# A change to a kernel

A Trainium2 kernel in Tile for eight cores. Each change is traced through the code before it is run; then its result is given, and at the end why.

## The inputs

From the reference program:

~~~python
D_MODEL = 1024
BATCH = 1
SEQ = 512
DEPTH = 2
CHUNK = 64
POOL_WIDTH = D_MODEL // 2
POOL_WINDOWS = (2, 4, 8, 16)
N_POOL_GROUPS = len(POOL_WINDOWS)
POOL_GROUP = POOL_WIDTH // N_POOL_GROUPS
SB_WIDTH = D_MODEL - POOL_WIDTH
SB_HEAD_DIM = 64
SB_HEADS = SB_WIDTH // SB_HEAD_DIM
Q_BLOCK = 128
IN_WIDTH = POOL_WIDTH + 3 * SB_WIDTH
D_FF = 2816
N_EXPERTS = 8
TOP_K = 2
EXPERT_FF = 2816
MOE_BLOCK = 256
N_DENSE = (DEPTH + 1) // 2
N_MOE = DEPTH // 2
DN_ALPHA = (2 * DEPTH) ** 0.25
DN_BETA = (8 * DEPTH) ** -0.25
LN_EPS = 1e-5
kernel_name = "hymba_pool_stickbreak_deepnorm_moe"
_drawn_inputs = setup_float32
def setup_float32(seed: int = 0) -> dict:
    key = jax.random.key(0)
    ks = jax.random.split(key, 24)
    f32 = jnp.float32
    nrm = lambda k, shape, s: jax.random.normal(k, shape, f32) * s
    x = jax.random.normal(ks[0], (BATCH, SEQ, D_MODEL), f32)
    ln_in_g = 1.0 + nrm(ks[1], (D_MODEL,), 0.02)
    ln_in_b = nrm(ks[2], (D_MODEL,), 0.02)
    w_in = nrm(ks[3], (DEPTH, D_MODEL, IN_WIDTH), D_MODEL ** -0.5)
    w_in = w_in.at[:, :, POOL_WIDTH + 2 * SB_WIDTH:].multiply(DN_BETA)
    pool_w = nrm(ks[4], (DEPTH, N_POOL_GROUPS, POOL_GROUP, POOL_GROUP), POOL_GROUP ** -0.5)
    pool_scale = 1.0 + nrm(ks[5], (DEPTH, POOL_WIDTH), 0.1)
    w_out = nrm(ks[6], (DEPTH, D_MODEL, D_MODEL), D_MODEL ** -0.5) * DN_BETA
    ln1_g = 1.0 + nrm(ks[7], (DEPTH, D_MODEL), 0.02)
    ln1_b = nrm(ks[8], (DEPTH, D_MODEL), 0.02)
    ffn_wg = nrm(ks[9], (N_DENSE, D_MODEL, D_FF), D_MODEL ** -0.5)
    ffn_wu = nrm(ks[10], (N_DENSE, D_MODEL, D_FF), D_MODEL ** -0.5)
    ffn_wd = nrm(ks[11], (N_DENSE, D_FF, D_MODEL), D_FF ** -0.5) * DN_BETA
    moe_router = nrm(ks[12], (N_MOE, D_MODEL, N_EXPERTS), D_MODEL ** -0.5)
    moe_wg = nrm(ks[13], (N_MOE, N_EXPERTS, D_MODEL, EXPERT_FF), D_MODEL ** -0.5)
    moe_wu = nrm(ks[14], (N_MOE, N_EXPERTS, D_MODEL, EXPERT_FF), D_MODEL ** -0.5)
    moe_wd = nrm(ks[15], (N_MOE, N_EXPERTS, EXPERT_FF, D_MODEL), EXPERT_FF ** -0.5) * DN_BETA
    ln2_g = 1.0 + nrm(ks[16], (DEPTH, D_MODEL), 0.02)
    ln2_b = nrm(ks[17], (DEPTH, D_MODEL), 0.02)
    return {"x": x, "ln_in_g": ln_in_g, "ln_in_b": ln_in_b, "w_in": w_in, "pool_w": pool_w,
            "pool_scale": pool_scale, "w_out": w_out, "ln1_g": ln1_g, "ln1_b": ln1_b,
            "ffn_wg": ffn_wg, "ffn_wu": ffn_wu, "ffn_wd": ffn_wd, "moe_router": moe_router,
            "moe_wg": moe_wg, "moe_wu": moe_wu, "moe_wd": moe_wd, "ln2_g": ln2_g, "ln2_b": ln2_b}
def setup_float32(seed=0):
    import zlib
    import numpy as np
    out = dict(_drawn_inputs(seed))
    spreads = {}
    factors = {}
    for name, (base, spread) in spreads.items():
        noise = np.random.default_rng([zlib.crc32(name.encode()), seed]).standard_normal(out[name].shape)
        drawn = base * np.exp(spread * noise) if base else spread * noise
        out[name] = __import__('jax').numpy.asarray(drawn.astype(out[name].dtype))
    for name, factor in factors.items():
        out[name] = (out[name] * factor).astype(out[name].dtype)
    return out
def setup_inputs():
    return {k: jnp.asarray(v).astype(jnp.bfloat16) for k, v in setup_float32(0).items()}
~~~

## The kernel

This version passes the check below. Parts that the changes do not touch are left out, as marked.

~~~python
import math
import contextlib
import numpy as np
import ml_dtypes
from concourse import mybir
import concourse.bass as bass
BF = mybir.dt.bfloat16
F32 = mybir.dt.float32
ACT = mybir.ActivationFunctionType
OP = mybir.AluOpType
AX = mybir.AxisListType
G = [list(range(8))]
SHARD = ("core_a", "core_b", "hbm")
ALPHA = math.sqrt(2.0)
EPS = 1e-5
C = 160
NEG = -1.0e30
bf16 = ml_dtypes.bfloat16
def input_shard_spec():
    return {
        "w_out": (None, None, SHARD),
        "ffn_wg": (None, None, SHARD),
        "ffn_wu": (None, None, SHARD),
        "ffn_wd": (None, None, SHARD),
        "moe_wg": (None, SHARD, None, None),
        "moe_wu": (None, SHARD, None, None),
        "moe_wd": (None, SHARD, None, None),
    }
def shared_consts():
    i = np.arange(128)
    ident = np.eye(128)
# ... lines 32 to 34 left out
    ones = np.ones((128, 128))
    ustrict = np.where(i[:, None] < i[None, :], 1.0, 0.0)
    iota = np.broadcast_to(np.arange(C), (128, C))
    rep = np.concatenate([np.arange(128)] + [np.arange(128, C)] * 4)
    iota2 = np.broadcast_to(rep, (128, rep.size))
    rep = np.zeros((128, 256))
    rep[2:4, 0:128] = 1.0
    rep[4, 128:256] = 1.0
    return np.concatenate([ident, negm, negu, negones, ones, ustrict, iota, iota2, rep], axis=1).astype(bf16)
def core_consts():
    i = np.arange(128)
    out = []
# ... lines 47 to 61 left out
        out.append(np.concatenate([b0, b1, boff, sel.reshape(128, 256), oneh], axis=1))
    return np.stack(out).astype(bf16)
def kernel(tc, ins, outs):
    nc = tc.nc
    V, S, P, T, SY = nc.vector, nc.scalar, nc.gpsimd, nc.tensor, nc.sync
    with contextlib.ExitStack() as es:
        cst = es.enter_context(tc.sbuf_pool(name="cst", bufs=1))
# ... lines 69 to 71 left out
        wk = wkes.enter_context(tc.sbuf_pool(name="wk", bufs=2))
        aes = contextlib.ExitStack()
        ap_ = aes.enter_context(tc.sbuf_pool(name="early", bufs=1, side="right"))
        exB = aes.enter_context(tc.sbuf_pool(name="exB", bufs=4, side="right"))
        ps = es.enter_context(tc.psum_pool(name="ps", bufs=8))
        pid = nc.partition_id()
        def bank(shape=(128, 512), dt=F32):
            return ps.tile(list(shape), dt, name="bank", tag="bank")
        def e8(shape, nm):
            return exA.tile(list(shape), BF, name=nm, tag="e8")
        def g8(shape, nm):
            return exB.tile(list(shape), BF, name=nm, tag="g8")
        def after(inst, on, sync=True):
            cls = mybir.DependencyClass.Sync if sync else mybir.DependencyClass.NoSync
            tc.add_manual_dep(inst.ins, on.ins.name, mybir.DependencyInfo(cls, mybir.DependencyReason.DATA), reason="paced")
# ... lines 87 to 90 left out
        NSC, NCC = sc_np.shape[1], cc_np.shape[2]
        xt = g8((128, 4, 1024), "xt")
        vrows = ap_.tile([72, 128], BF, name="vrows")
        def rows(ap):
            return ap.rearrange("(k p) -> k p", p=128)
        for t in range(4):
            (SY if t % 2 == 0 else S).dma_start(out=xt[:, t, :], in_=ins["x"][0, t * 128:(t + 1) * 128, :])
        shc = cst.tile([128, NSC], BF, name="shc")
        SY.dma_start(out=shc[:], in_=sc_d[:, :])
        SY.dma_start(out=vrows[0:8, :], in_=rows(ins["ln_in_g"][:]))
        SY.dma_start(out=vrows[8:16, :], in_=rows(ins["ln_in_b"][:]))
        ident = shc[:, 0:128]
# ... lines 103 to 105 left out
        ones = shc[:, 512:640]
# ... lines 107 to 112 left out
        wqk, wuv = [], []
        for l in range(2):
            wqk.append(ap_.tile([128, 8, 128], BF, name=f"wqk{l}"))
            wuv.append(ap_.tile([128, 8, 128], BF, name=f"wuv{l}"))
        def load_win(l):
            a, b = wqk[l], wuv[l]
            SY.dma_start(out=a[:, :, 0:64], in_=w_in_v[l, :, :, bass.ds(pid * 64 + 512, 64)])
            SY.dma_start(out=a[:, :, 64:128], in_=w_in_v[l, :, :, bass.ds(pid * 64 + 1024, 64)])
            SY.dma_start(out=b[:, :, 0:64], in_=w_in_v[l, :, :, bass.ds(pid * 64, 64)])
            SY.dma_start(out=b[:, :, 64:128], in_=w_in_v[l, :, :, bass.ds(pid * 64 + 1536, 64)])
        load_win(0)
        crc = cst.tile([128, NCC], BF, name="crc")
        SY.dma_start(out=crc[:], in_=cc_d[bass.ds(pid, 1), :, :].rearrange("o p f -> p (o f)"))
# ... lines 126 to 130 left out
        weffP, weffH = [], []
        for l in range(2):
            weffP.append(ap_.tile([64, 8, 137], BF, name=f"weffP{l}"))
            weffH.append(ap_.tile([64, 8, 137], BF, name=f"weffH{l}"))
        stage = {}
        def load_wout(l):
            po = ap_.tile([128, 4, 128], BF, name=f"po{l}")
            pp = ap_.tile([128, 4, 128], BF, name=f"pp{l}")
            SY.dma_start(out=pp[:], in_=ins["pool_w"][l].rearrange("g c d -> c g d"))
            SY.dma_start(out=po[:], in_=ins["w_out"][l, 0:512, :].rearrange("(g p) c -> p g c", p=128))
            SY.dma_start(out=weffH[l][:, :, 0:128], in_=ins["w_out"][l, 512:1024, :].rearrange("(r p) c -> p r c", p=64))
            stage[l] = (po, pp)
        SY.dma_start(out=vrows[16:32, :], in_=rows(ins["ln1_g"][:, :].flatten()))
        SY.dma_start(out=vrows[32:48, :], in_=rows(ins["ln1_b"][:, :].flatten()))
        SY.dma_start(out=vrows[48:56, :], in_=rows(ins["ln2_g"][0, :]))
        SY.dma_start(out=vrows[56:64, :], in_=rows(ins["ln2_b"][0, :]))
        SY.dma_start(out=vrows[64:72, :], in_=rows(ins["pool_scale"][:, :].flatten()))
        load_wout(0)
        wg0 = ap_.tile([128, 8, 352], BF, name="wg0")
        wu0 = ap_.tile([128, 8, 352], BF, name="wu0")
        wd0 = ap_.tile([128, 3, 8, 128], BF, name="wd0")
        SY.dma_start(out=wg0[:], in_=ins["ffn_wg"][0].rearrange("(k p) f -> p k f", p=128))
        SY.dma_start(out=wu0[:], in_=ins["ffn_wu"][0].rearrange("(k p) f -> p k f", p=128))
# ... lines 154 to 156 left out
        rt = ap_.tile([128, 8, 8], BF, name="rt")
        SY.dma_start(out=rt[:], in_=ins["moe_router"][0].rearrange("(k p) e -> p k e", p=128))
        MT = [(0, 128), (128, 128), (256, 96)]
        for m, (o, n) in enumerate(MT):
            SY.dma_start(out=wd0[0:n, m, :, :], in_=wd_v[o:o + n, :, :])
        wg = [cst.tile([128, 2816], BF, name=f"wg_{k}") for k in range(8)]
        wu = [cst.tile([128, 2816], BF, name=f"wu_{k}") for k in range(5)]
        chunks = []
        for half in range(2):
            for k in range(8):
                chunks.append((wg, "moe_wg", k, half))
                if k < 5:
                    chunks.append((wu, "moe_wu", k, half))
        def load_expert(n, on):
            for _ in range(n):
                if not chunks:
                    return
                w, nm, k, half = chunks.pop(0)
                sl = slice(half * 1408, (half + 1) * 1408)
                i = SY.dma_start(out=w[k][:, sl], in_=ins[nm][0, 0, k * 128:(k + 1) * 128, sl])
                if on is not None:
                    after(i, on)
        S.preload_act_table_set("softplus")
        nh = cst.tile([128, 4], F32, name="nh")
        P.memset(nh[:], -0.5)
        sqj = e8((128, 1024), "sqj")
        for t in range(4):
            mv = wk.tile([128, 2], F32, name="mv")
            ve = wk.tile([128, 1], F32, name="ve")
            if t % 2 == 0:
                stt = wk.tile([128, 2, 6], F32, name="stt")
# ... lines 188 to 197 left out
            rs = wk.tile([128, 1], F32, name="rs")
            P.tensor_tensor(rs[:], ve[:], nh[:, 0:1], OP.pow)
            V.tensor_scalar(xt[:, t, :], xt[:, t, :], mv[:, 0:1], rs[:], OP.subtract, OP.mult)
        vT0 = cst.tile([128, 16], F32, name="vT0")
        b = bank((128, 16), BF)
        T.transpose(b[:], vrows[0:16, :], ident[0:16, 0:16])
        V.tensor_copy(vT0[:], b[:])
        xT = g8((128, 2, 8, 256), "xT")
        for h in range(2):
            for k in range(8):
                b = bank((128, 256), BF)
                for u in range(2):
                    T.transpose(b[:, u * 128:(u + 1) * 128], xt[:, 2 * h + u, k * 128:(k + 1) * 128], ident)
                if k % 2 == 0:
                    S.activation(xT[:, h, k, :], b[:], ACT.Identity, bias=vT0[:, 8 + k:9 + k], scale=vT0[:, k:k + 1])
                else:
                    V.tensor_scalar(xT[:, h, k, :], b[:], vT0[:, k:k + 1], vT0[:, 8 + k:9 + k], OP.mult, OP.add)
        def send(cc, i, dst, src):
            inc = cc.remote_dma_broadcast_einops(dst, src, remote_sem=cc.sems[i], repeat="R p f -> S p R f")
            cc.wait_inc(cc.sems[i], inc, acquire=[dst])
            return cc.last_trigger
        def mixer(l, src, st, cc, yp, ya):
            qT = wk.tile([64, 512], BF, name="qT", bufs=1)
            kT = wk.tile([64, 512], BF, name="kT", bufs=1)
            uv = wk.tile([128, 4, 128], BF, name="uv", bufs=1)
            ypT = wk.tile([64, 512], BF, name="ypT", bufs=1)
            yT = wk.tile([64, 512], BF, name="yT", bufs=1)
            first = None
            zs, sps = {}, {}
            def proj(h):
                hs = slice(h * 256, (h + 1) * 256)
                b = bank((128, 256))
                for k in range(8):
                    i = T.matmul(b[:], lhsT=wqk[l][:, k, :], rhs=src[:, h, k, :], start=(k == 0), stop=(k == 7 and l == 0))
                if l == 1:
                    T.matmul(b[:], lhsT=corr["qk"][:], rhs=st[h]["rows"][0:2, :], start=False, stop=True)
                    V.scalar_tensor_tensor(qT[:, hs], b[0:64, :], 0.125, st[h]["rep"][0:64, 0, :], OP.mult, OP.mult)
                    V.tensor_tensor(kT[:, hs], b[64:128, :], st[h]["rep"][64:128, 0, :], OP.mult)
                else:
                    S.mul(qT[:, hs], b[0:64, :], 0.125)
                    V.tensor_copy(kT[:, hs], b[64:128, :])
                return i
            def proj_uv(h):
                b = bank((128, 2, 128))
                for u in range(2):
                    for k in range(8):
                        T.matmul(b[:, u, :], lhsT=src[:, h, k, u * 128:(u + 1) * 128], rhs=wuv[l][:, k, :], start=(k == 0 and u == 0), stop=(k == 7 and l == 0), skip_group_check=True)
                    if l == 1:
                        T.matmul(b[:, u, :], lhsT=st[h]["rows"][0:2, u * 128:(u + 1) * 128], rhs=corr["uv"][:], start=False, stop=True, skip_group_check=True)
                        V.tensor_scalar(uv[:, 2 * h + u, :], b[:, u, :], st[h]["rs"][:, u:u + 1], None, OP.mult)
                if l == 0:
                    V.tensor_copy(uv[:, 2 * h:2 * h + 2, :], b[:])
            plan = {0: [[(0, 0, 256, 0), (1, 128, 128, 256)]],
                    1: [[(2, 256, 256, 0), (3, 384, 128, 256)], [(0, 256, 256, 0), (1, 256, 256, 256)]]}
            def scores(h):
                for g, blocks in enumerate(plan[h]):
                    z = bank()
                    n = blocks[-1][3] + blocks[-1][2]
                    for i, c0, nc_, off in blocks:
                        diag = c0 == i * 128
                        T.matmul(z[:, off:off + nc_], lhsT=kT[:, i * 128:(i + 1) * 128], rhs=qT[:, c0:c0 + nc_], start=(off == 0), stop=False, skip_group_check=True)
                        if diag:
                            T.matmul(z[:, off:off + 128], lhsT=ident, rhs=negm, start=False, stop=False, skip_group_check=True)
                    sp = wk.tile([128, 512], BF, name="sp", bufs=3)
                    S.activation(sp[:, 0:n], z[:, 0:n], ACT.Softplus)
                    for i, c0, nc_, off in blocks:
                        zs[h, i] = (z, c0, nc_, off)
                        sps[h, i] = (sp, c0, nc_, off)
            def suffix(h):
                for g, blocks in enumerate(plan[h]):
                    z = zs[h, blocks[0][0]][0]
                    last = 2 * h + 1
                    for i, c0, nc_, off in blocks:
                        for j in range(i, last + 1):
                            sp, d0, m, offj = sps[h, j]
                            T.matmul(z[:, off + d0 - c0:off + nc_], lhsT=negu if j == i else negones, rhs=sp[:, offj:offj + m], start=False, stop=(j == last), skip_group_check=True)
            def attend(h):
                yb = bank((64, 256))
                t0 = h * 256
                for g, blocks in enumerate(plan[h]):
                    n = blocks[-1][3] + blocks[-1][2]
                    z = zs[h, blocks[0][0]][0]
                    at = wk.tile([128, 512], BF, name="at", bufs=2)
                    ex = S.activation(at[:, 0:n], z[:, 0:n], ACT.Exp)
                    for q, (i, c0, nc_, off) in enumerate(blocks):
                        T.matmul(yb[:, c0 - t0:c0 - t0 + nc_], lhsT=uv[:, i, 64:128], rhs=at[:, off:off + nc_], start=(g == 0 and q == 0), stop=(g == len(plan[h]) - 1 and q == len(blocks) - 1), skip_group_check=True)
                V.tensor_copy(yT[:, t0:t0 + 256], yb[:])
                tr = send(cc, 1 + h, ya[:, h], yT[:, t0:t0 + 256])
                return ex, tr
            first = proj(0)
            if l == 1:
# ... lines 289 to 299 left out
            for j in range(4):
                T.matmul(pb[:, j * 128:(j + 1) * 128], lhsT=uv[:, j, 0:64], rhs=band0 if j == 0 else band1, start=(j == 0), stop=(j == 0), skip_group_check=True)
                if j > 0:
                    T.matmul(pb[:, j * 128:(j + 1) * 128], lhsT=uv[:, j - 1, 0:64], rhs=bandx, start=False, stop=True, skip_group_check=True)
            V.tensor_copy(ypT[:], pb[:])
            send(cc, 0, yp[:], ypT[:])
            ex, tr = attend(1)
            return first, ex, tr
        def stats_of(r, h, cc, i, dst):
            sq = wk.tile([128, 256], BF, name="sq")
            V.tensor_tensor(sq[:], r, r, OP.mult)
            b = bank((128, 2, 2))
            for u in range(2):
                for j, s_ in enumerate((r, sq[:])):
                    T.matmul(b[:, u, j:j + 1], lhsT=s_[:, u * 128:(u + 1) * 128], rhs=ones[:, 0:1], start=True, stop=True)
            so = wk.tile([128, 4], F32, name="so")
            V.tensor_scalar(so[:], b[:].rearrange("p u j -> p (u j)"), 1.0 / 1024, None, OP.mult)
            return send(cc, i, dst, so[:])
        def ln_stats(sta, nm, trig):
            s4 = wk.tile([128, 2, 2], F32, name="s4")
            V.tensor_reduce(s4[:].rearrange("p u j -> p (u j)"), sta.rearrange("p s f -> p f s"), AX.X, OP.add)
            c = wk.tile([128, 5, 2], F32, name="c5")
            mu, var = s4[:, :, 0], c[:, 0, :]
            V.tensor_tensor(var, mu, mu, OP.mult)
            V.scalar_tensor_tensor(var, s4[:, :, 1], EPS, var, OP.add, OP.subtract)
            V.tensor_scalar(var, var, EPS, None, OP.max)
            rsk = sml.tile([128, 2], F32, name=f"rsk{nm}")
            after(P.tensor_tensor(rsk[:], var, nh[:, 0:2], OP.pow), trig, sync=False)
            rw = wk.tile([128, 2, 5], BF, name="rw")
            V.tensor_copy(rw[:, :, 0], mu)
            V.tensor_tensor(rw[:, :, 1], var, rsk[:], OP.mult)
            V.tensor_copy(rw[:, :, 2], rsk[:])
            V.tensor_tensor(rw[:, :, 3], rsk[:], rw[:, :, 2], OP.subtract)
            V.tensor_tensor(rw[:, :, 4], mu, rsk[:], OP.mult)
            b = bank((5, 256))
            for u in range(2):
                T.matmul(b[:, u * 128:(u + 1) * 128], lhsT=rw[:, u, :], rhs=ident, start=True, stop=True)
            rowst = sml.tile([5, 256], BF, name=f"rows{nm}")
            V.tensor_copy(rowst[:], b[:])
            b = bank((128, 2, 256))
            T.matmul(b[:, 0, :], lhsT=selrs, rhs=rowst[:], start=True, stop=True)
            T.matmul(b[:, 1, :], lhsT=selmm, rhs=rowst[:], start=True, stop=True)
            rep = wk.tile([128, 2, 256], F32, name="rep", bufs=2)
            S.copy(rep[:], b[:])
            return {"rs": rsk, "rows": rowst, "rep": rep}
        def own_normed(r, st, gi, bi):
            t1 = wk.tile([128, 256], F32, name="t1", bufs=1)
            h = wk.tile([128, 256], BF, name="hown", bufs=3)
            V.tensor_tensor(t1[:], r, st["rep"][:, 0, :], OP.mult)
            V.tensor_tensor(t1[:], t1[:], st["rep"][:, 1, :], OP.subtract)
            V.tensor_scalar(h[:], t1[:], vowna[:, VI[gi]:VI[gi] + 1], vowna[:, VI[bi]:VI[bi] + 1], OP.mult, OP.add)
            return h
        VI = {"in_g": 0, "in_b": 1, "l1g0": 2, "l1g1": 3, "l1b0": 4, "l1b1": 5, "l2g0": 6, "l2b0": 7}
        corr = {}
        vT = cst.tile([128, 72], BF, name="vT")
        vTf = cst.tile([128, 72], F32, name="vTf")
        b = bank((128, 72), BF)
        T.transpose(b[:], vrows[:], ident[0:72, 0:72])
        V.tensor_copy(vT[:], b[:])
        V.tensor_copy(vTf[:], vT[:])
        vown = cst.tile([128, 8], F32, name="vown")
        V.tensor_copy(vown[:], vTf[:, 0:64].rearrange("p (v k) -> p v k", k=8)[:, :, bass.ds(pid, 1)].rearrange("p v o -> p (v o)"))
        vowna = cst.tile([128, 8], F32, name="vowna")
        V.tensor_scalar(vowna[:], vown[:], ALPHA, None, OP.mult)
        def vcol(nm, k, f=False):
            c = VI[nm] * 8 + k
            return (vTf if f else vT)[:, c:c + 1]
        def fold_pool(l):
            po, pp = stage[l]
            b = bank((128, 4, 128), BF)
            for g in range(4):
                T.transpose(b[:, g, :], pp[:, g, :], ident)
            ppT = wk.tile([128, 4, 128], BF, name="ppT", tag="ppT", bufs=1)
            for g in range(4):
                V.tensor_scalar(ppT[:, g, :], b[:, g, :], vTf[:, 64 + l * 4 + g:65 + l * 4 + g], None, OP.mult)
            for q in range(2):
                b = bank((64, 4, 128))
                for i in range(4):
                    g, o = divmod(4 * q + i, 2)
                    T.matmul(b[:, i, :], lhsT=ppT[:, g, o * 64:(o + 1) * 64], rhs=po[:, g, :], start=True, stop=True)
                V.tensor_copy(weffP[l][:, 4 * q:4 * q + 4, 0:128], b[:])
        fold_pool(0)
        def gb_cols(nm, gn, bn):
            t = cst.tile([128, 8, 2], BF, name=nm)
            V.tensor_scalar(t[:, :, 0], vT[:, VI[gn] * 8:VI[gn] * 8 + 8], -1.0, None, OP.mult)
            V.tensor_copy(t[:, :, 1], vT[:, VI[bn] * 8:VI[bn] * 8 + 8])
            return t
        def correction(nm, w, gbc, n):
            b = bank((2, 352))
            for k in range(8):
                T.matmul(b[:, 0:n], lhsT=gbc[:, k, :], rhs=w[:, k, :], start=(k == 0), stop=(k == 7))
            c = cst.tile([2, n], BF, name=f"cr{nm}")
            V.tensor_copy(c[:], b[:, 0:n])
            corr[nm] = c
        yp = e8((64, 8, 512), "yp")
        ya = e8((64, 2, 8, 256), "ya")
        ra = e8((128, 2, 8, 256), "ra")
        sta = [sml.tile([128, 8, 4], F32, name=f"sta{h}", bufs=1) for h in range(2)]
        r0 = [sml.tile([128, 256], BF, name=f"r0{h}", bufs=1) for h in range(2)]
        with tc.collective(replica_groups=G, shared_outs=[yp[:], ya[:], ra[:], sta[0][:], sta[1][:]], sems=7) as cc:
            _, ex0, _ = mixer(0, xT, None, cc, yp, ya)
            after(S.preload_act_table_set("silu_and_others"), ex0, sync=False)
            pre = []
            for h in range(2):
                q = wk.tile([128, 256], BF, name="pre")
                V.tensor_scalar(q[:], xT[:, h, bass.ds(pid, 1), :].rearrange("p o f -> p (o f)"), vowna[:, 2:3], None, OP.mult)
                pre.append(q)
            gb1 = gb_cols("gb1", "l1g0", "l1b0")
            correction("g", wg0, gb1, 352)
            correction("u", wu0, gb1, 352)
            wob = []
            for h in range(2):
                b = bank((128, 256))
                for r in range(8):
                    T.matmul(b[:], lhsT=weffP[0][:, r, 0:128], rhs=yp[:, r, h * 256:(h + 1) * 256], start=(r == 0), stop=False)
                wob.append(b)
            for h in range(2):
                b = wob[h]
                for r in range(8):
                    T.matmul(b[:], lhsT=weffH[0][:, r, 0:128], rhs=ya[:, h, r, :], start=False, stop=(r == 7))
                rg_ = wk.tile([128, 256], BF, name="rsc")
                V.scalar_tensor_tensor(rg_[:], b[:], vown[:, 2:3], pre[h][:], OP.mult, OP.add)
                send(cc, 3 + 2 * h, ra[:, h], rg_[:])
                V.scalar_tensor_tensor(r0[h][:], xT[:, h, bass.ds(pid, 1), :].rearrange("p o f -> p (o f)"), ALPHA, b[:], OP.mult, OP.add)
                trst = stats_of(r0[h][:], h, cc, 4 + 2 * h, sta[h][:])
        gt = [g8((128, 2, 8, 256), f"gt{m}") for m in range(3)]
        rb_ = g8((128, 2, 8, 256), "rb")
        stb = [sml.tile([128, 8, 4], F32, name=f"stb{h}", bufs=1) for h in range(2)]
        r1 = [sml.tile([128, 256], BF, name=f"r1{h}", bufs=1) for h in range(2)]
        with tc.collective(replica_groups=G, shared_outs=[gt[0][:], gt[1][:], gt[2][:], rb_[:], stb[0][:], stb[1][:]], sems=10) as cc:
            lst = []
            for h in range(2):
                bs = []
                for m, (o, n) in enumerate(MT):
                    b = bank((128, 2, 256))
                    for i, wt in enumerate((wg0, wu0)):
                        for k in range(8):
                            T.matmul(b[0:n, i, :], lhsT=wt[:, k, o:o + n], rhs=ra[:, h, k, :], start=(k == 0 and i == 0), stop=False, skip_group_check=True)
                    bs.append(b)
                    if m == 0:
                        lst.append(ln_stats(sta[h][:], f"a{h}", trst))
                for m, (o, n) in enumerate(MT):
                    b = bs[m]
                    for i, cn in enumerate(("g", "u")):
                        T.matmul(b[0:n, i, :], lhsT=corr[cn][:, o:o + n], rhs=lst[h]["rows"][0:2, :], start=False, stop=True, skip_group_check=True)
                    tg = wk.tile([128, 2, 256], BF, name="tg")
                    V.tensor_tensor(tg[0:n], b[0:n], lst[h]["rep"][0:n, 0:1, :].broadcast_to([n, 2, 256]), OP.mult)
                    sg = wk.tile([128, 256], BF, name="sg")
                    si = S.activation(sg[0:n, :], tg[0:n, 0, :], ACT.Silu)
                    G_ = wk.tile([128, 256], BF, name="G")
                    V.tensor_tensor(G_[0:n, :], sg[0:n, :], tg[0:n, 1, :], OP.mult)
                    tr = send(cc, 3 * h + m, gt[m][0:n, h], G_[0:n, :])
                    load_expert((2, 1, 2)[m], tr)
            pre = S.preload_act_table_set("softplus")
            after(pre, si, sync=False)
            for h in range(2):
                hown = own_normed(r0[h][:], lst[h], "l1g0", "l1b0")
                b = bank((128, 256))
                for m, (o, n) in enumerate(MT):
                    for r in range(8):
                        T.matmul(b[:], lhsT=wd0[0:n, m, r, :], rhs=gt[m][0:n, h, r, :], start=(m == 0 and r == 0), stop=(m == 2 and r == 7))
                hg = wk.tile([128, 256], BF, name="pre")
                V.tensor_scalar(hg[:], hown[:], vown[:, 6:7], None, OP.mult)
                rg_ = wk.tile([128, 256], BF, name="rsc")
                V.scalar_tensor_tensor(rg_[:], b[:], vown[:, 6:7], hg[:], OP.mult, OP.add)
                send(cc, 6 + 2 * h, rb_[:, h], rg_[:])
                V.tensor_tensor(r1[h][:], b[:], hown[:], OP.add)
                trst = stats_of(r1[h][:], h, cc, 7 + 2 * h, stb[h][:])
        gb2 = gb_cols("gb2", "l2g0", "l2b0")
        correction("qk", wqk[1], gb2, 128)
        correction("uv", wuv[1], gb2, 128)
        fold_pool(1)
        rg = ap_.tile([128, 8, 8], BF, name="rg")
        rbt = ap_.tile([128, 8, 8], BF, name="rbt")
        for k in range(8):
            V.tensor_scalar(rg[:, k, :], rt[:, k, :], vcol("l1g1", k, True), None, OP.mult)
            V.tensor_scalar(rbt[:, k, :], rt[:, k, :], vcol("l1b1", k, True), None, OP.mult)
        gbR = cst.tile([128, 2, 8], F32, name="gbR")
        for i, src in enumerate((rg, rbt)):
            b = bank((128, 8))
            for k in range(8):
                T.matmul(b[:], lhsT=ones, rhs=src[:, k, :], start=(k == 0), stop=(k == 7))
            V.tensor_copy(gbR[:, i, :], b[:])
        idR = cst.tile([128, 137], BF, name="idR")
        V.tensor_copy(idR[:, 0:128], ident)
        V.tensor_copy(idR[:, 128:136], rg[:, bass.ds(pid, 1), :].rearrange("p o e -> p (o e)"))
        V.memset(idR[:, 136:137], 1.0)
        for w in (weffP[1], weffH[1]):
            b = bank((128, 8, 64), BF)
            for r in range(8):
                T.transpose(b[:, r, :], w[:, r, 0:128], ident[0:64, 0:64])
            wT = wk.tile([128, 8, 64], BF, name="wT", tag="ppT", bufs=1)
            V.tensor_copy(wT[:], b[:])
            b = bank((64, 8, 16))
            for r in range(8):
                T.matmul(b[:, r, 0:9], lhsT=wT[:, r, :], rhs=idR[:, 128:137], start=True, stop=True)
            V.tensor_copy(w[:, :, 128:137], b[:, :, 0:9])
        yp = e8((64, 8, 512), "yp")
        ya = e8((64, 2, 8, 256), "ya")
        rM = e8((128, 2, 8, 256), "rM")
        stM = [sml.tile([128, 8, 20], F32, name=f"stM{h}", bufs=1) for h in range(2)]
        with tc.collective(replica_groups=G, shared_outs=[yp[:], ya[:], rM[:], stM[0][:], stM[1][:]], sems=7) as cc:
            lst = [ln_stats(stb[h][:], f"b{h}", trst) for h in range(2)]
            f1, ex1, tr = mixer(1, rb_, lst, cc, yp, ya)
            load_expert(5, f1)
            pre = S.preload_act_table_set("silu_and_others")
            after(pre, ex1, sync=False)
            wob = []
            for h in range(2):
                hown = own_normed(r1[h][:], lst[h], "l2g0", "l2b0")
                b = bank((128, 2, 137))
                for u in range(2):
                    t = 2 * h + u
                    for r in range(8):
                        T.matmul(b[:, u, :], lhsT=yp[:, r, t * 128:(t + 1) * 128], rhs=weffP[1][:, r, :], start=(r == 0 and u == 0), stop=False, skip_group_check=True)
                    T.matmul(b[:, u, :], lhsT=hown[:, u * 128:(u + 1) * 128], rhs=idR[:], start=False, stop=False, skip_group_check=True)
                wob.append(b)
            for h in range(2):
                b = wob[h]
                for u in range(2):
                    for r in range(8):
                        T.matmul(b[:, u, :], lhsT=ya[:, h, r, u * 128:(u + 1) * 128], rhs=weffH[1][:, r, :], start=False, stop=(r == 7), skip_group_check=True)
                rtm = wk.tile([128, 2, 128], BF, name="rtm")
                sto = wk.tile([128, 2, 10], F32, name="sto")
                junk = wk.tile([128, 128], BF, name="junk")
                V.tensor_copy(rtm[:], b[:, :, 0:128])
                for u in range(2):
                    S.activation(junk[:], b[:, u, 0:128], ACT.Square, accum_out=sto[:, u, 9:10])
                V.tensor_copy(sto[:, :, 0:9], b[:, :, 128:137])
                send(cc, 3 + 2 * h, rM[:, h], rtm[:].rearrange("p t f -> p (t f)"))
                send(cc, 4 + 2 * h, stM[h][:], sto[:].rearrange("p t f -> p (t f)"))
        aes.close()
        late = es.enter_context(tc.sbuf_pool(name="late", bufs=1, side="right", reuse_waits="tile"))
        wu += [late.tile([128, 2816], BF, name=f"wu_{k}") for k in range(5, 8)]
        chunks[:] = [(wu, "moe_wu", k, 0) for k in range(5, 8)] + [c for c in chunks if c[3] == 0] + [(wu, "moe_wu", k, 1) for k in range(5, 8)] + [c for c in chunks if c[3] == 1]
        load_expert(32, cc.last_trigger)
        wd = [late.tile([128, 2, 1024], BF, name=f"wd_{k}") for k in range(11)]
        for k in range(11):
            SY.dma_start(out=wd[k][:], in_=ins["moe_wd"][0, 0, k * 256:(k + 1) * 256, :].rearrange("(j p) d -> p j d", p=128))
        gb = late.tile([64, 4, 1024], BF, name="gb")
        for i, nm in enumerate(("ln1_g", "ln1_b", "ln2_g", "ln2_b")):
            SY.dma_start(out=gb[:, i, :], in_=ins[nm][1:2, :].broadcast_to([64, 1024]))
        st = sml.tile([128, 4, 10], F32, name="st", bufs=1)
        for h in range(2):
            V.tensor_reduce(st[:, 2 * h:2 * h + 2, :].rearrange("p t f -> p (t f)"), stM[h][:].rearrange("p s f -> p f s"), AX.X, OP.add)
        wkes.close()
        mo = es.enter_context(tc.sbuf_pool(name="mo", bufs=1, reuse_waits="tile"))
        mu = mo.tile([128, 4], F32, name="mu4", bufs=1)
        V.tensor_scalar(mu[:], st[:, :, 8], 1.0 / 1024, None, OP.mult)
        va = mo.tile([128, 4], F32, name="va4", bufs=1)
        V.tensor_tensor(va[:], mu[:], mu[:], OP.mult)
        V.scalar_tensor_tensor(va[:], st[:, :, 9], 1.0 / 1024, va[:], OP.mult, OP.subtract)
        V.tensor_scalar(va[:], va[:], 0.0, EPS, OP.max, OP.add)
        rs = mo.tile([128, 4], F32, name="rs4", bufs=1)
# ... lines 554 to 557 left out
        lg = mo.tile([128, 4, 8], F32, name="lg", bufs=1)
        tm = mo.tile([128, 4, 8], F32, name="tm", bufs=1)
        def bt(ap):
            return ap.unsqueeze(2).broadcast_to([128, 4, 8])
        def be(ap):
            return ap.unsqueeze(1).broadcast_to([128, 4, 8])
        V.tensor_tensor(tm[:], bt(mu[:]), be(gbR[:, 0, :]), OP.mult)
        V.tensor_tensor(lg[:], st[:, :, 0:8], tm[:], OP.subtract)
        V.tensor_tensor(lg[:], lg[:], bt(rs[:]), OP.mult)
        V.tensor_tensor(lg[:], lg[:], be(gbR[:, 1, :]), OP.add)
        m8 = mo.tile([128, 4, 8], F32, name="m8", bufs=1)
        for t in range(4):
            V.max(m8[:, t, :], lg[:, t, :])
        lo = mo.tile([128, 4], F32, name="lo", bufs=1)
        V.tensor_tensor(tm[:], lg[:], be(oneh), OP.mult)
        V.tensor_reduce(lo[:], tm[:], AX.X, OP.add)
        msk = mo.tile([128, 4], F32, name="msk", bufs=1)
        V.tensor_tensor(msk[:], lo[:], m8[:, :, 1], OP.is_ge)
        d2 = mo.tile([128, 4], F32, name="d2", bufs=1)
        V.tensor_tensor(d2[:], m8[:, :, 1], m8[:, :, 0], OP.add)
        V.scalar_tensor_tensor(d2[:], lo[:], 2.0, d2[:], OP.mult, OP.subtract)
        gate = mo.tile([128, 4], F32, name="gate", bufs=1)
        S.activation(gate[:], d2[:], ACT.Tanh, scale=0.5)
        V.tensor_scalar(gate[:], gate[:], 0.5, 0.5, OP.mult, OP.add)
        mb = mo.tile([128, 2, 4], BF, name="mb2", bufs=1)
# ... lines 583 to 586 left out
        b = bank((128, 4))
        T.matmul(b[:], lhsT=ustrict, rhs=mb[:, 0, :], start=True, stop=False)
        T.matmul(b[:], lhsT=ones, rhs=mb[:, 1, :], start=False, stop=True)
        pos = mo.tile([128, 4], F32, name="pos", bufs=1)
        V.scalar_tensor_tensor(pos[:], b[:], 1.0, msk[:], OP.add, OP.mult)
        V.tensor_scalar(pos[:], pos[:], -1.0, None, OP.add)
        Pm = mo.tile([128, 4, C], BF, name="Pm", bufs=1)
        Pg = mo.tile([128, 4, 256], BF, name="Pg", bufs=1)
# ... lines 595 to 598 left out
        hs = mo.tile([128, 8, C], BF, name="hs", bufs=1)
        for k in range(8):
# ... lines 601 to 603 left out
            if k % 2 == 0:
                S.activation(hs[:, k, :], b[:], ACT.Identity, bias=vcol("l1b1", k, True), scale=vcol("l1g1", k, True))
            else:
                V.tensor_scalar(hs[:, k, :], b[:], vcol("l1g1", k, True), vcol("l1b1", k, True), OP.mult, OP.add)
        GE = mo.tile([128, 22, C], BF, name="GE", bufs=1)
        for j in range(22):
# ... lines 610 to 613 left out
            sg = mo.tile([128, C], BF, name="sge", bufs=3)
            S.activation(sg[:], b[:, 0, :], ACT.Silu)
            V.tensor_tensor(GE[:, j, :], b[:, 1, :], sg[:], OP.mult)
        PT = mo.tile([128, 2, 4, 128], BF, name="PT", bufs=1)
# ... lines 618 to 622 left out
        hr = mo.tile([64, 1024], BF, name="hr", bufs=1)
        for h in range(2):
# ... lines 625 to 627 left out
            tmp = mo.tile([64, 512], BF, name="tmpr")
# ... lines 629 to 631 left out
        stt = mo.tile([64, 2, 6], F32, name="sttf", bufs=1)
        fin_b = []
        for h in range(2):
# ... lines 635 to 640 left out
            ysb = mo.tile([128, 2, 512], BF, name="ysb")
            S.copy(ysb[:, 0, :], y0[:])
            V.tensor_copy(ysb[:, 1, :], y1[:])
            sc = mo.tile([128, 4, 512], BF, name="sc")
# ... lines 645 to 653 left out
            with tc.collective(replica_groups=G, shared_outs=[rc[:]], sems=1) as cc:
                inc = cc.remote_dma_broadcast_einops(rc[:], sc[:], remote_sem=cc.sems[0], rearrange="R (S p) t d -> S (t p) R d", sizes={"p": 16})
                cc.wait_inc(cc.sems[0], inc, acquire=[rc[:]])
            f = bank((64, 512))
            for r in range(8):
# ... lines 659 to 662 left out
        mv = mo.tile([64, 2], F32, name="mvf", bufs=1)
        V.bn_aggr(mv[:], stt[:].rearrange("p a b -> p (a b)"))
        ve = mo.tile([64, 1], F32, name="vef", bufs=1)
        V.tensor_scalar(ve[:], mv[:, 1:2], EPS, None, OP.add)
        rsf = mo.tile([64, 1], F32, name="rsf", bufs=1)
        P.tensor_tensor(rsf[:], ve[:], nh[0:64, 0:1], OP.pow)
        fin = mo.tile([64, 1024], BF, name="fin", bufs=1)
# ... lines 670 to 681 left out
~~~

## The check

Each version is built for the chip and then run in the instruction-level simulator with its race detector on. The run must end, and the outputs must be finite and agree with the reference within bounds. A version can fail by a data race, a semaphore race, a deadlock, NaN or inf, wrong values, a read of memory that it has not written, or a refusal by the build. The simulator fills memory that was never written with NaN and refuses most reads of bytes that still belong to an earlier tile. Tile gives a tile its slot at its first write; tiles of one tag take their slots in the order in which the code first writes them, while other ready work may be reordered; a deadlock over slots is found when the kernel is built. The race detector takes semaphore waits and drains, with what follows from them, as order. Queue order serves between TensorE's matmuls and transposes, except in the row-tile case below; on another engine it does not order a compute instruction's write after an earlier compute instruction's read, whatever the distance. It also counts as data races, when nothing orders them, two engines on one PSUM bank and 32-partition quadrant, reads included; two matmuls from different row tiles of one tiling mode into one bank and quadrant; and two Pool instructions in which different Q7 cores both read or both write the same 16 partitions, the cores being counted from each operand's start partition. A wait on an engine's compute instruction covers its earlier compute instructions. Most reads of SBUF or PSUM bytes last written under another tensor's name are refused, padding included.

## Change 1, to the kernel above

~~~diff
--- before.py
+++ after.py
@@ -230,7 +230,7 @@
                 for k in range(8):
                     i = T.matmul(b[:], lhsT=wqk[l][:, k, :], rhs=src[:, h, k, :], start=(k == 0), stop=(k == 7 and l == 0))
                 if l == 1:
-                    T.matmul(b[:], lhsT=corr["qk"][:], rhs=st[h]["rows"][0:2, :], start=False, stop=True)
+                    T.matmul(b[:], lhsT=corr["qkuv"][:, 0, :], rhs=st[h]["rows"][0:2, :], start=False, stop=True)
                     V.scalar_tensor_tensor(qT[:, hs], b[0:64, :], 0.125, st[h]["rep"][0:64, 0, :], OP.mult, OP.mult)
                     V.tensor_tensor(kT[:, hs], b[64:128, :], st[h]["rep"][64:128, 0, :], OP.mult)
                 else:
@@ -243,7 +243,7 @@
                     for k in range(8):
                         T.matmul(b[:, u, :], lhsT=src[:, h, k, u * 128:(u + 1) * 128], rhs=wuv[l][:, k, :], start=(k == 0 and u == 0), stop=(k == 7 and l == 0), skip_group_check=True)
                     if l == 1:
-                        T.matmul(b[:, u, :], lhsT=st[h]["rows"][0:2, u * 128:(u + 1) * 128], rhs=corr["uv"][:], start=False, stop=True, skip_group_check=True)
+                        T.matmul(b[:, u, :], lhsT=st[h]["rows"][0:2, u * 128:(u + 1) * 128], rhs=corr["qkuv"][:, 1, :], start=False, stop=True, skip_group_check=True)
                         V.tensor_scalar(uv[:, 2 * h + u, :], b[:, u, :], st[h]["rs"][:, u:u + 1], None, OP.mult)
                 if l == 0:
                     V.tensor_copy(uv[:, 2 * h:2 * h + 2, :], b[:])
@@ -384,12 +384,21 @@
             V.tensor_scalar(t[:, :, 0], vT[:, VI[gn] * 8:VI[gn] * 8 + 8], -1.0, None, OP.mult)
             V.tensor_copy(t[:, :, 1], vT[:, VI[bn] * 8:VI[bn] * 8 + 8])
             return t
-        def correction(nm, w, gbc, n):
-            b = bank((2, 352))
-            for k in range(8):
-                T.matmul(b[:, 0:n], lhsT=gbc[:, k, :], rhs=w[:, k, :], start=(k == 0), stop=(k == 7))
-            c = cst.tile([2, n], BF, name=f"cr{nm}")
-            V.tensor_copy(c[:], b[:, 0:n])
+        def correction(nm, ws, gbc, n):
+            tiles = [(i, o, min(128, n - o)) for i in range(len(ws)) for o in range(0, n, 128)]
+            b = bank((128, len(tiles), 2))
+            for q, (i, o, m) in enumerate(tiles):
+                for k in range(8):
+                    T.matmul(b[0:m, q, :], lhsT=ws[i][:, k, o:o + m], rhs=gbc[:, k, :], start=(q == 0 and k == 0), stop=(k == 7), skip_group_check=True)
+            col = wk.tile([128, 6, 2], BF, name="ccol")
+            V.tensor_copy(col[:, 0:len(tiles), :], b[:])
+            c = cst.tile([2, len(ws), n], BF, name=f"cr{nm}")
+            for i in range(len(ws)):
+                b = bank((2, n))
+                for q, (j, o, m) in enumerate(tiles):
+                    if j == i:
+                        T.matmul(b[:, o:o + m], lhsT=col[0:m, q, :], rhs=ident[0:m, 0:m], start=True, stop=True)
+                V.tensor_copy(c[:, i, :], b[:])
             corr[nm] = c
         yp = e8((64, 8, 512), "yp")
         ya = e8((64, 2, 8, 256), "ya")
@@ -404,9 +413,6 @@
                 q = wk.tile([128, 256], BF, name="pre")
                 V.tensor_scalar(q[:], xT[:, h, bass.ds(pid, 1), :].rearrange("p o f -> p (o f)"), vowna[:, 2:3], None, OP.mult)
                 pre.append(q)
-            gb1 = gb_cols("gb1", "l1g0", "l1b0")
-            correction("g", wg0, gb1, 352)
-            correction("u", wu0, gb1, 352)
             wob = []
             for h in range(2):
                 b = bank((128, 256))
@@ -422,34 +428,79 @@
                 send(cc, 3 + 2 * h, ra[:, h], rg_[:])
                 V.scalar_tensor_tensor(r0[h][:], xT[:, h, bass.ds(pid, 1), :].rearrange("p o f -> p (o f)"), ALPHA, b[:], OP.mult, OP.add)
                 trst = stats_of(r0[h][:], h, cc, 4 + 2 * h, sta[h][:])
+        gb1 = gb_cols("gb1", "l1g0", "l1b0")
+        correction("gu", (wg0, wu0), gb1, 352)
+        load_expert(4, trst)
+        def prepare_layer1():
+            gb2 = gb_cols("gb2", "l2g0", "l2b0")
+            correction("qkuv", (wqk[1], wuv[1]), gb2, 128)
+            fold_pool(1)
+            rg = ap_.tile([128, 8, 8], BF, name="rg")
+            rbt = ap_.tile([128, 8, 8], BF, name="rbt")
+            V.tensor_tensor(rg[:], rt[:], vT[:, 24:32].unsqueeze(2).broadcast_to([128, 8, 8]), OP.mult)
+            V.tensor_tensor(rbt[:], rt[:], vT[:, 40:48].unsqueeze(2).broadcast_to([128, 8, 8]), OP.mult)
+            gbR = cst.tile([128, 2, 8], F32, name="gbR")
+            for i, src in enumerate((rg, rbt)):
+                b = bank((128, 8))
+                for k in range(8):
+                    T.matmul(b[:], lhsT=ones, rhs=src[:, k, :], start=(k == 0), stop=(k == 7))
+                V.tensor_copy(gbR[:, i, :], b[:])
+            idR = cst.tile([128, 137], BF, name="idR")
+            V.tensor_copy(idR[:, 0:128], ident)
+            V.tensor_copy(idR[:, 128:136], rg[:, bass.ds(pid, 1), :].rearrange("p o e -> p (o e)"))
+            V.memset(idR[:, 136:137], 1.0)
+            for w in (weffP[1], weffH[1]):
+                b = bank((128, 8, 64), BF)
+                for r in range(8):
+                    T.transpose(b[:, r, :], w[:, r, 0:128], ident[0:64, 0:64])
+                wT = wk.tile([128, 8, 64], BF, name="wT", tag="ppT", bufs=1)
+                V.tensor_copy(wT[:], b[:])
+                b = bank((64, 8, 16))
+                for r in range(8):
+                    T.matmul(b[:, r, 0:9], lhsT=wT[:, r, :], rhs=idR[:, 128:137], start=True, stop=True)
+                V.tensor_copy(w[:, :, 128:137], b[:, :, 0:9])
+            return gbR, idR
         gt = [g8((128, 2, 8, 256), f"gt{m}") for m in range(3)]
         rb_ = g8((128, 2, 8, 256), "rb")
         stb = [sml.tile([128, 8, 4], F32, name=f"stb{h}", bufs=1) for h in range(2)]
         r1 = [sml.tile([128, 256], BF, name=f"r1{h}", bufs=1) for h in range(2)]
         with tc.collective(replica_groups=G, shared_outs=[gt[0][:], gt[1][:], gt[2][:], rb_[:], stb[0][:], stb[1][:]], sems=10) as cc:
-            lst = []
-            for h in range(2):
-                bs = []
-                for m, (o, n) in enumerate(MT):
-                    b = bank((128, 2, 256))
-                    for i, wt in enumerate((wg0, wu0)):
-                        for k in range(8):
-                            T.matmul(b[0:n, i, :], lhsT=wt[:, k, o:o + n], rhs=ra[:, h, k, :], start=(k == 0 and i == 0), stop=False, skip_group_check=True)
-                    bs.append(b)
-                    if m == 0:
-                        lst.append(ln_stats(sta[h][:], f"a{h}", trst))
-                for m, (o, n) in enumerate(MT):
-                    b = bs[m]
-                    for i, cn in enumerate(("g", "u")):
-                        T.matmul(b[0:n, i, :], lhsT=corr[cn][:, o:o + n], rhs=lst[h]["rows"][0:2, :], start=False, stop=True, skip_group_check=True)
-                    tg = wk.tile([128, 2, 256], BF, name="tg")
-                    V.tensor_tensor(tg[0:n], b[0:n], lst[h]["rep"][0:n, 0:1, :].broadcast_to([n, 2, 256]), OP.mult)
-                    sg = wk.tile([128, 256], BF, name="sg")
-                    si = S.activation(sg[0:n, :], tg[0:n, 0, :], ACT.Silu)
-                    G_ = wk.tile([128, 256], BF, name="G")
-                    V.tensor_tensor(G_[0:n, :], sg[0:n, :], tg[0:n, 1, :], OP.mult)
-                    tr = send(cc, 3 * h + m, gt[m][0:n, h], G_[0:n, :])
-                    load_expert((2, 1, 2)[m], tr)
+            lst = [None, None]
+            def ffn_mm(h, m):
+                o, n = MT[m]
+                b = bank((128, 2, 256))
+                for i, wt in enumerate((wg0, wu0)):
+                    for k in range(8):
+                        T.matmul(b[0:n, i, :], lhsT=wt[:, k, o:o + n], rhs=ra[:, h, k, :], start=(k == 0 and i == 0), stop=False, skip_group_check=True)
+                return b
+            def ffn_act(h, m, b):
+                o, n = MT[m]
+                for i in range(2):
+                    T.matmul(b[0:n, i, :], lhsT=corr["gu"][:, i, o:o + n], rhs=lst[h]["rows"][0:2, :], start=False, stop=True, skip_group_check=True)
+                tg = wk.tile([128, 2, 256], BF, name="tg")
+                V.tensor_tensor(tg[0:n], b[0:n], lst[h]["rep"][0:n, 0:1, :].broadcast_to([n, 2, 256]), OP.mult)
+                sg = wk.tile([128, 256], BF, name="sg")
+                si = S.activation(sg[0:n, :], tg[0:n, 0, :], ACT.Silu)
+                G_ = wk.tile([128, 256], BF, name="G")
+                V.tensor_tensor(G_[0:n, :], sg[0:n, :], tg[0:n, 1, :], OP.mult)
+                send(cc, 3 * h + m, gt[m][0:n, h], G_[0:n, :])
+                return si
+            bs = {}
+            bs[0, 0] = ffn_mm(0, 0)
+            lst[0] = ln_stats(sta[0][:], "a0", trst)
+            bs[0, 1] = ffn_mm(0, 1)
+            lst[1] = ln_stats(sta[1][:], "a1", trst)
+            ffn_act(0, 0, bs[0, 0])
+            bs[0, 2] = ffn_mm(0, 2)
+            ffn_act(0, 1, bs[0, 1])
+            bs[1, 0] = ffn_mm(1, 0)
+            ffn_act(0, 2, bs[0, 2])
+            bs[1, 1] = ffn_mm(1, 1)
+            ffn_act(1, 0, bs[1, 0])
+            gbR, idR = prepare_layer1()
+            bs[1, 2] = ffn_mm(1, 2)
+            ffn_act(1, 1, bs[1, 1])
+            si = ffn_act(1, 2, bs[1, 2])
             pre = S.preload_act_table_set("softplus")
             after(pre, si, sync=False)
             for h in range(2):
@@ -465,35 +516,6 @@
                 send(cc, 6 + 2 * h, rb_[:, h], rg_[:])
                 V.tensor_tensor(r1[h][:], b[:], hown[:], OP.add)
                 trst = stats_of(r1[h][:], h, cc, 7 + 2 * h, stb[h][:])
-        gb2 = gb_cols("gb2", "l2g0", "l2b0")
-        correction("qk", wqk[1], gb2, 128)
-        correction("uv", wuv[1], gb2, 128)
-        fold_pool(1)
-        rg = ap_.tile([128, 8, 8], BF, name="rg")
-        rbt = ap_.tile([128, 8, 8], BF, name="rbt")
-        for k in range(8):
-            V.tensor_scalar(rg[:, k, :], rt[:, k, :], vcol("l1g1", k, True), None, OP.mult)
-            V.tensor_scalar(rbt[:, k, :], rt[:, k, :], vcol("l1b1", k, True), None, OP.mult)
-        gbR = cst.tile([128, 2, 8], F32, name="gbR")
-        for i, src in enumerate((rg, rbt)):
-            b = bank((128, 8))
-            for k in range(8):
-                T.matmul(b[:], lhsT=ones, rhs=src[:, k, :], start=(k == 0), stop=(k == 7))
-            V.tensor_copy(gbR[:, i, :], b[:])
-        idR = cst.tile([128, 137], BF, name="idR")
-        V.tensor_copy(idR[:, 0:128], ident)
-        V.tensor_copy(idR[:, 128:136], rg[:, bass.ds(pid, 1), :].rearrange("p o e -> p (o e)"))
-        V.memset(idR[:, 136:137], 1.0)
-        for w in (weffP[1], weffH[1]):
-            b = bank((128, 8, 64), BF)
-            for r in range(8):
-                T.transpose(b[:, r, :], w[:, r, 0:128], ident[0:64, 0:64])
-            wT = wk.tile([128, 8, 64], BF, name="wT", tag="ppT", bufs=1)
-            V.tensor_copy(wT[:], b[:])
-            b = bank((64, 8, 16))
-            for r in range(8):
-                T.matmul(b[:, r, 0:9], lhsT=wT[:, r, :], rhs=idR[:, 128:137], start=True, stop=True)
-            V.tensor_copy(w[:, :, 128:137], b[:, :, 0:9])
         yp = e8((64, 8, 512), "yp")
         ya = e8((64, 2, 8, 256), "ya")
         rM = e8((128, 2, 8, 256), "rM")
@@ -501,7 +523,7 @@
         with tc.collective(replica_groups=G, shared_outs=[yp[:], ya[:], rM[:], stM[0][:], stM[1][:]], sems=7) as cc:
             lst = [ln_stats(stb[h][:], f"b{h}", trst) for h in range(2)]
             f1, ex1, tr = mixer(1, rb_, lst, cc, yp, ya)
-            load_expert(5, f1)
+            load_expert(9, f1)
             pre = S.preload_act_table_set("silu_and_others")
             after(pre, ex1, sync=False)
             wob = []
@@ -527,18 +549,19 @@
                     S.activation(junk[:], b[:, u, 0:128], ACT.Square, accum_out=sto[:, u, 9:10])
                 V.tensor_copy(sto[:, :, 0:9], b[:, :, 128:137])
                 send(cc, 3 + 2 * h, rM[:, h], rtm[:].rearrange("p t f -> p (t f)"))
-                send(cc, 4 + 2 * h, stM[h][:], sto[:].rearrange("p t f -> p (t f)"))
+                trm = send(cc, 4 + 2 * h, stM[h][:], sto[:].rearrange("p t f -> p (t f)"))
         aes.close()
         late = es.enter_context(tc.sbuf_pool(name="late", bufs=1, side="right", reuse_waits="tile"))
         wu += [late.tile([128, 2816], BF, name=f"wu_{k}") for k in range(5, 8)]
         chunks[:] = [(wu, "moe_wu", k, 0) for k in range(5, 8)] + [c for c in chunks if c[3] == 0] + [(wu, "moe_wu", k, 1) for k in range(5, 8)] + [c for c in chunks if c[3] == 1]
-        load_expert(32, cc.last_trigger)
+        load_expert(32, trm)
         wd = [late.tile([128, 2, 1024], BF, name=f"wd_{k}") for k in range(11)]
         for k in range(11):
-            SY.dma_start(out=wd[k][:], in_=ins["moe_wd"][0, 0, k * 256:(k + 1) * 256, :].rearrange("(j p) d -> p j d", p=128))
+            i = SY.dma_start(out=wd[k][:], in_=ins["moe_wd"][0, 0, k * 256:(k + 1) * 256, :].rearrange("(j p) d -> p j d", p=128))
+            after(i, trm)
         gb = late.tile([64, 4, 1024], BF, name="gb")
         for i, nm in enumerate(("ln1_g", "ln1_b", "ln2_g", "ln2_b")):
-            SY.dma_start(out=gb[:, i, :], in_=ins[nm][1:2, :].broadcast_to([64, 1024]))
+            after(SY.dma_start(out=gb[:, i, :], in_=ins[nm][1:2, :].broadcast_to([64, 1024])), trm)
         st = sml.tile([128, 4, 10], F32, name="st", bufs=1)
         for h in range(2):
             V.tensor_reduce(st[:, 2 * h:2 * h + 2, :].rearrange("p t f -> p (t f)"), stM[h][:].rearrange("p s f -> p f s"), AX.X, OP.add)
~~~

### Trace

1. The diff, hunk by hunk.
 - `proj`: the correction operand becomes `corr["qkuv"][:, 0, :]`, `[2, 128]`.
 - `proj_uv`: the correction operand becomes `corr["qkuv"][:, 1, :]`.
 - `correction`: rewritten. Weights become the stationary operand, into a PSUM bank `(128, len(tiles), 2)`; a new `wk` tile `ccol` `[128, 6, 2]`; then a bank `(2, n)` per weight and `cr{nm}` `[2, len(ws), n]` in `cst`.
 - First collective: `gb1` and the corrections move behind it, with `load_expert(4, trst)`.
 - `prepare_layer1`: holds the former code between collectives. `rg` and `rbt` become broadcast `tensor_tensor` products.
 - FFN collective: `ffn_mm` and `ffn_act` are interleaved by hand; `load_expert` calls leave it; `prepare_layer1()` runs inside it.
 - Old layer-1 block removed.
 - `load_expert(9, f1)` replaces 5.
 - The tail loads of `wu`, `wd`, `gb` wait on `trm`.

2. `proj` and `proj_uv`. `c = cst.tile([2, len(ws), n], ...)` with `ws=(wqk[1], wuv[1])` and n=128 gives `[2, 2, 128]`. Index 0 is qk and index 1 is uv, matching the two uses. Both operands start at partition 0 in SBUF, K=2, as `rows[0:2, :]` does. The name `qkuv` is set by `prepare_layer1()` before `mixer(1, ...)`. These hunks close.

3. `correction("gu", (wg0, wu0), gb1, 352)`, run by hand. `tiles` uses `range(0, 352, 128)` = 0, 128, 256 for each of two weights.
 - q=0: (0, 0, 128); q=1: (0, 128, 128); q=2: (0, 256, min(128, 96)=96).
 - q=3: (1, 0, 128); q=4: (1, 128, 128); q=5: (1, 256, 96).

 The bank is `(128, 6, 2)` fp32, 48 bytes per partition, one bank. Each trip writes `b[0:m, q, :]` with 8 matmuls.

4. Is accumulation right under a single `start` at q=0, k=0? That matmul has M=128, so its zero region is the whole bank on all four quadrants; by the Trainium skill (PSUM), only bits are cleared, never data. The later groups use other columns, find clear bits, overwrite at k=0 and add for k=1..7. The sums are right wherever they are written. The operands are legal: `ws[i][:, k, o:o+m]` is stationary with M up to 128, and `gbc[:, k, :]` is a moving operand of two columns.

5. Which bytes of `b` are written in all?
 - q=0,1,3,4: partitions 0 to 127, columns 0-3 and 6-9.
 - q=2: partitions 0 to 95, columns 4 and 5.
 - q=5: partitions 0 to 95, columns 10 and 11.

 Partitions 96 to 127 of columns 4, 5, 10 and 11 get no write. M=96 is exactly three quadrants, so quadrant 3 is not even touched by rounding, and the skill's PSUM page says inactive partitions keep their data anyway. The `start` matmul wrote only columns 0 and 1.

6. Who reads them? `V.tensor_copy(col[:, 0:len(tiles), :], b[:])` takes all 128 partitions and all 6×2 columns. It therefore reads the 32×4 unwritten words. Is there a fill before it? `bank()` only calls `ps.tile`, and no memset stands between it and the copy. The eight `bank` slots have been cycled many times by then (the `xT` transposes alone take 16), so those words are either an earlier tile's data or, where that earlier tile was narrow, never written. Either way the check refuses the read. That the results would go unused, since the next matmul reads `col[0:m, q, :]` with m=96, does not help: the copy itself is the read. By contrast the surrounding code restricts such reads, as in `b[0:n]` with n=96 in the FFN and `b[:, :, 0:9]` of a 16-wide bank.

7. The rest of `correction`. The second stage writes `b[:, o:o+m]` for o=0, 128, 256: all 352 columns, 1408 bytes, within 2 KiB. Each is a lone matmul with `start=True`, so cleared bits harm nothing already finished. K is 128 or 96. `ident[0:96, 0:96]` is proper. For `qkuv`, tiles are two of m=128, so `b` `(128, 2, 2)` is fully written and the copy is complete; only the 352-wide call leaves a hole.

8. Moved corrections. `gb1` reads `vT`, written before the first collective; `wg0` and `wu0` are loaded early. The `ccol` growth is small, 24 bytes each plus padding in two slots. `crgu` at 1408 bytes equals the former two of 704.

9. `load_expert` counts. There are 16 `wg` and 10 `wu` chunks, 26 in all. Now 4 go, then 9, and 13 remain; the rebuild adds 6, making 19, and `load_expert(32, trm)` drains them, returning when empty. `trm` is last assigned at h=1, the last send of that collective. Every chunk is loaded once.

10. FFN order. `lst[0]` is set before `ffn_act(0, 0)`, and `lst[1]` before `ffn_act(1, 0)`. Bank demand: `bs00`, `bs01` and the stats banks at the start; around `prepare_layer1` only `bs[1,1]` stays open, plus transient banks, so eight slots do not run out. `rep` has two slots for two live statistics, both read by `own_normed` later. `sends` use sems `3*h+m`, 0 to 5, once each; the rest are 6 to 9, so ten suffice. `si` is the last Silu, and the softplus preload follows it.

11. `prepare_layer1`. `vT[:, 24:32]` is `VI["l1g1"]`=3 times 8, and 40:48 is `l1b1`=5. `vTf` is a copy of `vT`, so the product is unchanged. Both SBUF inputs start at partition 0. `weffP[1]` columns 0:128 are written by `fold_pool(1)` first, inside the function; `stage[1]` and `weffH[1]` need `load_wout(1)`, among lines left out and used by the earlier version too. `gbR` and `idR` are returned under the same names. No fault appears here. `attend`, `mixer`, `scores`, `core_consts` and `shared_consts` are partly left out, and the finding does not need them.

12. Weighing. The one fault is the full-height `tensor_copy` over `b[:]` in the 352-wide correction, which reads partitions 96 to 127 of columns 4, 5, 10, 11 without a write under that tile. It happens on every schedule and precedes the FFN collective. The forecast is a refused read of unwritten or another tile's bytes.

Verdict before the run: it reads memory that it has not written, or goes out of bounds (chance of passing: 5 in 100).

### Result

The version read memory that it had not written, or went out of bounds.

~~~text
concourse.bass_interp.WorkerFailure: Worker process crashed during simulation: 1 (exit code 1), 2 (exit code 1), 3 (exit code 1), 4 (exit code 1), 5 (exit code 1), 6 (exit code 1), 7 (exit code 1), 8 (exit code 1)
Worker 1 raised RuntimeError: Attempt to read data for psum tensor bank_543 (id: 36) accessed memory that's potentially conflicting with
- bank_277 (line 79, id: 12)
(The other workers' errors are in this exception's `raised`, and on stderr.)
~~~

## Trying a fix

Step 6 of the trace found this fault. In the message, "bank_543 (id: 36)" is the tensor being read, which fits `b[:]` in the 352-wide `correction`, and "bank_277 (line 79, id: 12)" the earlier tile still holding the 32 unwritten partitions. The copy must name written bytes only.

~~~diff
--- before.py
+++ after.py
@@ -392,5 +392,6 @@
                     T.matmul(b[0:m, q, :], lhsT=ws[i][:, k, o:o + m], rhs=gbc[:, k, :], start=(q == 0 and k == 0), stop=(k == 7), skip_group_check=True)
             col = wk.tile([128, 6, 2], BF, name="ccol")
-            V.tensor_copy(col[:, 0:len(tiles), :], b[:])
+            for q, (i, o, m) in enumerate(tiles):
+                V.tensor_copy(col[0:m, q, :], b[0:m, q, :])
             c = cst.tile([2, len(ws), n], BF, name=f"cr{nm}")
             for i in range(len(ws)):
~~~

Each copy now takes `b[0:m, q, :]`, exactly what its eight matmuls wrote, and the second stage reads only `col[0:m, q, :]`, so no hole is read in either tile. Six small copies replace one; slots and space totals stay. The remaining risk is a fault that the crash hid: slot order of `bank` or `ppT` with `prepare_layer1` inside the collective, or the paced loads. The build already passed, which rules out a slot deadlock. Chance of passing: 82 in 100.

The patched version passed the check.

The run confirms that the 352-wide `correction` runs without the refused read; the patched version was not run on a chip. The patch cures the fault: each copy names only rows that its matmuls wrote. It gives up the single copy, for six small ones in the 352-wide call and two in the 128-wide call, and adds no ordering dependency by hand. The code shows no other such place.

## Why change 1 failed

The rule that decides the case is the check's: most reads of bytes last written under another tensor's name are refused, a `tensor_copy`'s among them, whether or not the values are used later. Before the change, `correction` wrote `b[:, 0:n]` of a two-row bank and copied back exactly `b[:, 0:n]`, so no row was left over.

On a chip the stale words would reach only `col[96:128, 2]` and `col[96:128, 5]`, while the failing version's next matmul takes `col[0:m, q, :]` with m = 96. They are never used, so only the checker objects (not run on a chip).

The trace in hindsight. Steps 5 and 6 decided it: the third tile of each weight has 96 rows, and the copy takes 128.

Step 10 holds: in code order `ffn_act(0, 2, ...)` and `ffn_act(1, 0, ...)` precede `prepare_layer1()`, so of the FFN banks only `bs[1, 1]` is open there. Step 11 is false in one remark: `attend` and `scores` are printed in full, and of the five functions that it names only `mixer`, `core_consts` and `shared_consts` have lines left out. The finding does not rest on that remark.

Step 6 left open whether the bytes were never written or another tile's; the message settles it as another tile's. Step 11 rested on left-out lines for `load_wout(1)`; the patched version, which changes only the copy, bears that out by passing, as it does the FFN order of step 10 and the load counts of step 9.

To carry over. When a matmul loop writes a PSUM tile in pieces and any piece has fewer rows than the tile, compare the rows written per column with the rows that the evacuating copy reads, even if the surplus is never used.
